# A change to a kernel

A Trainium2 kernel in Tile. Each change is traced through the code before it is run; then its result is given, and at the end why.

## The inputs

From the reference program:

~~~python
D_MODEL = 1024
BATCH = 1
SEQ = 512
DEPTH = 1
GRID_W = 64
CTX_LEN = 256
NA_HEADS = 8
NA_HEAD_DIM = 64
NA_WIN_ROWS = 8
NA_WIN_COLS = 16
GDN_HEADS = 4
GDN_HEAD_DIM = 128
GDN_CONV = 5
GDN_CHUNK = 64
D_FF = 2816
N_MOD = 9
ROPE_THETA = 10000.0
LN_EPS = 1e-6
NORM_EPS = 1e-6
DEEPNORM_ALPHA = (2 * DEPTH) ** 0.25
DEEPNORM_BETA = (8 * DEPTH) ** -0.25
NA_W = NA_HEADS * NA_HEAD_DIM
GDN_W = GDN_HEADS * GDN_HEAD_DIM
IN_SIZES = (NA_W, NA_W, NA_W, 3 * GDN_W, GDN_W, 2 * GDN_HEADS, 2 * GDN_HEADS, D_MODEL, D_MODEL)
kernel_name = 'hybrid_natten_gdn_macaron_dit_layer'
_drawn_inputs = setup_inputs
def setup_inputs(seed: int = 0) -> dict:
    key = jax.random.key(seed)
    ks = jax.random.split(key, 22)
    f32 = jnp.float32
    def nrm(k, shape, scale=1.0):
        return jax.random.normal(k, shape, f32) * scale
    n_in = sum(IN_SIZES)
    dt = jnp.exp(jax.random.uniform(ks[14], (DEPTH, 2, GDN_HEADS), f32, math.log(1e-3), math.log(1e-1)))
    return {
        'x': nrm(ks[0], (BATCH, SEQ, D_MODEL)),
        'c': nrm(ks[1], (BATCH, D_MODEL)),
        'ctx': nrm(ks[2], (BATCH, CTX_LEN, D_MODEL)),
        'c_ctx': nrm(ks[3], (D_MODEL,)),
        'w_ada': nrm(ks[4], (DEPTH, D_MODEL, N_MOD * D_MODEL), 0.5 * D_MODEL ** -0.5),
        'b_ada': nrm(ks[5], (DEPTH, N_MOD * D_MODEL), 0.02),
        'ln_g': 1.0 + nrm(ks[6], (DEPTH, 3, D_MODEL), 0.02),
        'ln_b': nrm(ks[7], (DEPTH, 3, D_MODEL), 0.02),
        'ffn1_w_in': nrm(ks[8], (DEPTH, D_MODEL, 2 * D_FF), D_MODEL ** -0.5),
        'ffn1_w_out': nrm(ks[9], (DEPTH, D_FF, D_MODEL), DEEPNORM_BETA * D_FF ** -0.5),
        'w_in': nrm(ks[10], (DEPTH, D_MODEL, n_in), D_MODEL ** -0.5),
        'na_rpb': nrm(ks[11], (DEPTH, NA_HEADS, 2 * NA_WIN_ROWS - 1, 2 * NA_WIN_COLS - 1), 0.1),
        'gdn_conv_w': nrm(ks[12], (DEPTH, GDN_CONV, 3 * GDN_W), GDN_CONV ** -0.5),
        'gdn_a_log': jnp.log(jax.random.uniform(ks[13], (DEPTH, 2, GDN_HEADS), f32, 1.0, 16.0)),
        'gdn_dt_bias': dt + jnp.log(-jnp.expm1(-dt)),
        'gdn_norm_w': 1.0 + nrm(ks[15], (DEPTH, GDN_HEAD_DIM), 0.02),
        'w_pa': nrm(ks[16], (DEPTH, NA_W, D_MODEL), NA_W ** -0.5),
        'w_pb': nrm(ks[17], (DEPTH, GDN_W, D_MODEL), GDN_W ** -0.5),
        'w_o': nrm(ks[18], (DEPTH, D_MODEL, D_MODEL), DEEPNORM_BETA * D_MODEL ** -0.5),
        'ffn2_w_in': nrm(ks[19], (DEPTH, D_MODEL, 2 * D_FF), D_MODEL ** -0.5),
        'ffn2_w_out': nrm(ks[20], (DEPTH, D_FF, D_MODEL), DEEPNORM_BETA * D_FF ** -0.5),
    }
def setup_inputs(seed=0):
    import zlib
    import numpy as np
    out = dict(_drawn_inputs(seed))
    spreads = {}
    factors = {'ctx': 5.743,
     'c_ctx': 3.452,
     'b_ada': 7.221,
     'na_rpb': 8.0,
     'gdn_a_log': 5.941,
     'gdn_dt_bias': 3.325,
     'gdn_norm_w': 8.0}
    for name, (base, spread) in spreads.items():
        noise = np.random.default_rng([zlib.crc32(name.encode()), seed]).standard_normal(out[name].shape)
        drawn = base * np.exp(spread * noise) if base else spread * noise
        out[name] = __import__('jax').numpy.asarray(drawn.astype(out[name].dtype))
    for name, factor in factors.items():
        out[name] = (out[name] * factor).astype(out[name].dtype)
    return out
~~~

## The kernel

This version passes the check below. Parts that the changes do not touch are left out, as marked.

~~~python
from contextlib import nullcontext
import math
from contextlib import ExitStack
import numpy as np
import concourse.bass as bass
import concourse.tile as tile
from concourse import mybir
F32 = mybir.dt.float32
F32R = mybir.dt.float32r
AF = mybir.ActivationFunctionType
ALU = mybir.AluOpType
AX = mybir.AxisListType.X
PSUM = bass.MemoryType.PSUM
DRAM = bass.MemoryType.DRAM
P = 128
D = 1024
KT = D // P
NX = 512
NCT = 256
# ... lines 20 to 36 left out
def _win_index():
    tiles, idx = [], {}
    for name, n in (("k", 4), ("v", 4), ("q", 4), ("va", 4), ("ka", 4), ("qa", 4), ("z", 4), ("ga", 8), ("gb", 8)):
        for m in range(n):
            idx[(name, m)] = len(tiles)
            tiles.append(SEC[name] + m * P)
    return tiles, idx
WIN_COLS, WIN_IDX = _win_index()
def body(ctx, tc, I, out, dbg=None):
    nc = tc.nc
    V, S, G, T = nc.vector, nc.scalar, nc.gpsimd, nc.tensor
# ... lines 48 to 59 left out
    def tl(p, shape, tag, bufs=1, dt=F32):
        uid[0] += 1
        return p.tile(list(shape), dt, name=f"{tag}_{uid[0]}", tag=tag, bufs=bufs)
# ... lines 63 to 67 left out
    dp, close_dp = pool("dp", space=DRAM)
# ... lines 69 to 76 left out
    bcol = tl(cp, [P, 72], "bcol")
    colx = tl(cp, [P, 72], "colx")
    colc = tl(cp, [P, 72], "colc")
    marks = {}
    def rsqrt_eps(sp, src, n, scale=None, eng=G):
        ve = tl(sp, [P, n], f"ve{n}", 4)
        if scale is None:
            marks["ve"] = eng.tensor_scalar(ve[:], src, EPS, None, op0=ALU.add).ins
        else:
            G.tensor_scalar(ve[:], src, scale, EPS, op0=ALU.mult, op1=ALU.add)
        rs = tl(sp, [P, n], f"rs{n}", 4)
        G.tensor_tensor(rs[:], ve[:], mhalf[:, 0:n], ALU.pow)
        return rs
    def ln_stats(sp, src):
        st = tl(sp, [P, 2, 6], "bst", 4)
        V.bn_stats(st[:, 0, :], src[:, 0:512])
        V.bn_stats(st[:, 1, :], src[:, 512:1024])
        mv = tl(sp, [P, 2], "bmv", 4)
        V.bn_aggr(mv[:], st[:])
        return mv, rsqrt_eps(sp, mv[:, 1:2], 1, eng=V)
    def ln_norm(sp, dst, src, act=False, eng=V):
        mv, rs = ln_stats(sp, src)
        if act:
            nb = tl(sp, [P, 1], "nb", 4)
            marks["nb"] = V.tensor_scalar(nb[:], mv[:, 0:1], rs[:, 0:1], -1.0, op0=ALU.mult, op1=ALU.mult).ins
            marks["y"] = S.activation(dst, src[:], AF.Identity, bias=nb[:, 0:1], scale=rs[:, 0:1]).ins
        else:
            eng.tensor_scalar(dst, src[:], mv[:, 0:1], rs[:, 0:1], op0=ALU.subtract, op1=ALU.mult)
    def split(src, hi, lo, behind=()):
        with tc.issue_after(behind[0]) if behind and behind[0] else nullcontext():
            S.copy(hi, src)
        with tc.issue_after(behind[1]) if behind else nullcontext():
            marks["lo"] = V.tensor_tensor(lo, src, hi.bitcast(F32), ALU.subtract).ins
    def to_u(tp, pp, xn, uh, ul, c0, scale, shift, tag="u32", behind=()):
        u32 = tl(tp, [P, KT, P], tag)
        for hb in range(2):
            ps = tl(pp, [P, 4, P], "ps", 8)
            for q in range(4):
                k = hb * 4 + q
                T.transpose(ps[:, q, :], xn[:, k * P:(k + 1) * P], ident)
            for q in range(4):
                k = hb * 4 + q
                S.activation(u32[:, k, :], ps[:, q, :], AF.Identity, bias=shift[:, k:k + 1], scale=scale[:, k:k + 1])
            ks = slice(hb * 4, hb * 4 + 4)
            split(u32[:, ks], uh[:, ks, c0:c0 + P], ul[:, ks, c0:c0 + P], behind)
        return u32
    class Stream:
        def __init__(self, wp, srcs, bufs, ahead):
            self.wp, self.srcs, self.bufs, self.ahead = wp, list(srcs), bufs, ahead
            self.q, self.i, self.extra, self.raw, self.behind = [], 0, {}, None, {}
        def fill(self, n):
            while len(self.q) < n and self.i < len(self.srcs):
                src, p, bufs, rp, rb = self.srcs[self.i], self.wp, self.bufs, self.wp, self.bufs
                if isinstance(src, tuple):
                    if src[1] not in self.extra:
                        return
                    p, bufs, rp, rb = self.extra[src[1]]
# ... lines 134 to 140 stand in the diff
                self.q.append((hi, lo))
                self.i += 1
        def get(self, ahead=None):
            self.fill((self.ahead if ahead is None else ahead) + 1)
            return self.q.pop(0)
    def mm3(ps, wh, wl, uh, ul, nk=KT):
        for k in range(nk):
            mm3k(ps, wh, wl, uh, ul, k, nk)
    def mm3k(ps, wh, wl, uh, ul, k, nk=KT):
        a, b = wh[:, k * P:k * P + P], wl[:, k * P:k * P + P]
        T.matmul(ps, a, uh[:, k, :], start=(k == 0), stop=False)
        T.matmul(ps, a, ul[:, k, :], start=False, stop=False)
        marks["mm"] = T.matmul(ps, b, uh[:, k, :], start=False, stop=(k == nk - 1)).ins
    def down(pp, ws, hs, ntt, kl, pre=(), between=None, after=None, pieces=0, post=(), n=None):
        banks = [[tl(pp, [P, 512], "ps", 8) for _ in range(2)] for _ in range(ntt)]
        done = [0] * ntt
        def one(i, t, wh, wl, cols=((0, 0, 512), (1, 0, 512)), first=None, last=None):
            hh, hl = hs[i]
            if first is None:
                first, last = done[t] == 0, done[t] == nk - 1
                done[t] += 1
            sl = slice(t * P, (t + 1) * P)
            for j, (a, b) in enumerate(((hh, wh), (hh, wl), (hl, wh))):
                for d, c0, c1 in cols:
                    T.matmul(banks[t][d][:, c0:c1], a[:, sl], b[:, d * 512 + c0:d * 512 + c1], start=first and j == 0, stop=last and j == 2)
# ... lines 166 to 171 left out
            if between:
                between(j)
        tail = list(post)
        if kl:
            ws.fill(kl)
            tail = [(i, ws.get(0)) for i in range(n - kl, n)] + tail
        if tail:
            for t in range(ntt):
                if pieces and t == ntt - 1:
                    n = 1024 // pieces
                    for c in range(0, 1024, n):
                        for j, (i, w) in enumerate(tail):
                            one(i, t, *w, ((c // 512, c % 512, c % 512 + n),), False, j == len(tail) - 1)
                    continue
                for j, (i, w) in enumerate(tail):
                    one(i, t, *w)
                    if after:
                        after(t, j, banks[t])
        return banks, tail
# ... lines 191 to 198 stand in the diff
        g = tl(p, [P, D], "lng")
        b = tl(p, [P, D], "lnb")
        nc.sync.dma_start(g[:], I["ln_g"][i:i + 1, :].broadcast_to([P, D]))
        nc.sync.dma_start(b[:], I["ln_b"][i:i + 1, :].broadcast_to([P, D]))
        return g, b
    def post_ln(sp, t, g, b):
        mv, rs = ln_stats(sp, t)
        V.scalar_tensor_tensor(t[:], t[:], mv[:, 0:1], g[:], op0=ALU.subtract, op1=ALU.mult)
        marks["x2"] = V.scalar_tensor_tensor(t[:], t[:], rs[:, 0:1], b[:], op0=ALU.mult, op1=ALU.add).ins
    def ffn_unit(tp, pp, A, B, uh, ul, n, hh, hl):
        pa = tl(pp, [P, n], "ps", 8)
        pb = tl(pp, [P, n], "ps", 8)
        mm3(pa[:], A[0], A[1], uh, ul)
        mm3(pb[:], B[0], B[1], uh, ul)
        glu(tp, pa, pb, n, hh, hl)
    gated_by = [None]
    def glu(tp, pa, pb, n, hh, hl):
        s = tl(tp, [P, NX], "fs", 2)
# ... lines 217 to 224 stand in the diff
        for d in range(2):
            T.matmul(ps[d][:], one_row[:], r[0:1, w, d * 512:(d + 1) * 512], start=True, stop=True)
# ... lines 227 to 233 stand in the diff
                raw = raw_of[0]()
# ... lines 235 to 241 stand in the diff
                V.scalar_tensor_tensor(col[:, sl], col[:, sl], float(sec % 3 == 1), bcol[:, sl], op0=ALU.add, op1=ALU.add)
                if (w, sec) in gates:
                    rows_due.append((col[:, sl], gates[(w, sec)]))
            yield
    def secs(col, s):
        return col[:, s * 8:s * 8 + 8]
    wp, close_wp = pool("w")
    WB = 2
    wx, close_wx = pool("w1x")
    cr, close_cr = pool("cr1")
    crow = tl(cr, [P, 2, D], "crow")
    N1 = 8
    N2 = NF - N1
    CX = 384
    L0, L1, K0, K1 = slice(0, CX), slice(CX, 2 * CX), slice(0, 4), slice(4, 8)
    up, close_up = pool("u1")
    tl(up, [P, 16], "gap")
    uh = tl(up, [P, KT, 2 * CX], "uh", 1, F32R)
    ul = tl(up, [P, KT, 2 * CX], "ul", 1, F32R)
# ... lines 261 to 265 left out
    tp, close_tp = pool("t1")
# ... lines 267 to 269 left out
    def raw1():
        raws[0] += 1
        k = raws[0] % 5
        return tl(tp, [P, D], "wr") if k == 0 else tl(tp, [P, D], "ra", 2) if k > 2 else tl(wp, [P, D], "wr", WB)
    def rows(w, ks):
        return [w[k * P:(k + 1) * P, :] for k in ks]
    def tok_src(kind, t):
        return I["x" if kind == "x" else "ctx"][t * P:(t + 1) * P, :]
    xn = {"x": [], "c": []}
    def modulate_k(pp, kind, k):
        w, col, c0, n = (0, colx, 0, NX) if kind == "x" else (1, colc, NX, NCT)
        for sec in range(2):
            raw = raw1()
            nc.sync.dma_start(raw[:], I["w_adaT"][sec * KT + k])
            dot_cols(tp, raw, crow[:, w], col, sec * 8 + k)
        for sec in range(2):
            s = sec * 8 + k
            V.scalar_tensor_tensor(col[:, s:s + 1], col[:, s:s + 1], float(sec), bcol[:, s:s + 1], op0=ALU.add, op1=ALU.add)
        ps = tl(pp, [P, n], "ps", PSB[0])
        for t, x_t in enumerate(xn[kind]):
            T.transpose(ps[:, t * P:(t + 1) * P], x_t[:, k * P:(k + 1) * P], ident)
        u32 = ur[k][:].rearrange("p a n -> p (a n)")[:, c0:c0 + n]
        S.activation(u32, ps[:], AF.Identity, bias=col[:, k:k + 1], scale=col[:, 8 + k:9 + k])
        split(u32, uh[:, k, c0:c0 + n], ul[:, k, c0:c0 + n])
    def order1():
        t = lambda fs: [I["up1"][2 * f + j] for f in fs for j in range(2)]
        dn = lambda a, b: rows(I["dn1"], range(a, b))
        o = t(range(F0, N1)) + t(range(N1)) + dn(0, N1) + dn(0, N1 - 2)
        return [(w, "x") if j % 3 == 1 else w for j, w in enumerate(o)]
    def h_x():
        h = tl(hxp, [P, 2, NX], "hx", N1, F32R)
        return h[:, 0], h[:, 1]
    def h_c():
# ... lines 303 to 310 stand in the diff
    for t in range(4):
        x_t = tl(st0, [P, D], f"x{t}")[:]
        (nc.scalar if t % 2 else nc.sync).dma_start(x_t, tok_src("x", t))
        xn["x"].append(x_t)
    nc.scalar.dma_start(ident, I["ident"])
    spread_crow(pp0, crow, 0)
    for x_t in xn["x"]:
        ln_norm(tp, x_t, x_t, act=True)
    nc.sync.dma_start(bcol[:], I["b_col"])
    w0, acc0 = [], []
    raw0 = [tl(tp, [P, 3, 512], "s")[:].rearrange("p a n -> p (a n)")[:, 0:D], tl(hxp, [P, 2, NX], "hx", N1, F32R)[:].rearrange("p a n -> p (a n)").bitcast(F32)]
    def start_f(f):
        for j in range(2):
            raw = raw0[j]
            nc.sync.dma_start(raw, I["up1"][2 * f + j])
            if 2 * f + j < 3:
                hi, lo = [(tl(wp, [P, D], n, WB, F32R) if 2 * f + j < 2 else tl(wx, [P, D], n, 1, F32R))[:] for n in ("wh", "wl")]
            else:
                hi, lo = [tl(hxp, [P, 2, NX], "hx", N1, F32R)[:].rearrange("p a n -> p (a n)") for _ in range(2)]
            split(raw, hi, lo)
            w0.append((hi, lo))
            acc0.append(tl(pp0, [P, NX], "acc", 2 * F0))
    def start_mm(i, k):
        (wh, wl), ps, sl = w0[i], acc0[i][:], slice(k * P, (k + 1) * P)
        T.matmul(ps, wh[:, sl], uxh[:, k, :], start=(k == 0), stop=False)
        T.matmul(ps, wh[:, sl], uxl[:, k, :], start=False, stop=False)
        T.matmul(ps, wl[:, sl], uxh[:, k, :], start=False, stop=(k == KT - 1))
# ... lines 338 to 345 left out
    for f in range(F0):
        hx.append(h_x())
        glu(tp, acc0[2 * f], acc0[2 * f + 1], NX, *hx[-1])
    close_pp0()
    PSB[0] = 8
    pp, close_pp = pool("pp1", space=PSUM)
    ws = Stream(wp, order1(), WB, 1)
    ws.raw = raw1
    ws.extra["x"] = (wx, 1, None, 0)
    spread_crow(pp, crow, 1)
    for t in range(2):
        raw = raw1()
        nc.sync.dma_start(raw[:], tok_src("c", t))
        xn["c"].append(tl(st0, [P, D], f"x{t}")[:])
        ln_norm(tp, xn["c"][t], raw, act=True)
    gates = {k: tl(dp, [8, P], "gate")[:] for k in ((0, 2), (1, 2), (0, 5), (0, 8))}
    ada_tp, ada_raw, rows_due = [tp], [raw1], []
    ada = ada_gen(ada_tp, ada_raw, crow)
    def rows_out(p, tag, bufs):
        while rows_due:
            to_row(tl(p, [P, 512], tag, bufs)[0:8, 0:P], pp, *rows_due.pop(0))
    def ada_step(n=1, behind="lo"):
        marks["dot"] = marks[behind]
        for _ in range(n):
            next(ada, None)
    for f in range(F0, N1):
        hx.append(h_x())
# ... lines 373 to 379 stand in the diff
        for o, i0, i1 in ((a, b, a), (b, d, b), (d, d, a), (c, c, d)):
            V.tensor_tensor(o, i0, i1, ALU.subtract)
        split(b, uh[:, k, L1], ul[:, k, L1])
        for i, t in ((5, a), (6, d), (4, c)):
            trow[i, k] = r = row_tile(F32R)
            split(t, r[:, 0], r[:, 1])
    close_st0()
    hcp, close_hcp = pool("hc1", "right")
# ... lines 388 to 401 stand in the diff
        def __init__(self, f):
            self.f, self.w = f, {}
            self.ra, self.rb = tl(tp, [P, D], "ra", 2), tl(wp, [P, D], "wr", WB)
            nc.sync.dma_start(self.ra[:], I["up1"][2 * f])
            nc.sync.dma_start(self.rb[:], I["up1"][2 * f + 1])
        def keep(self, src, hi, lo, ns):
            split(src, hi, lo)
            for j, n in enumerate(ns):
                c = slice(512 * j, 512 * j + 512)
                self.w[n] = hi[:, c], lo[:, c]
        def prep_a(self):
            self.keep(self.ra[:], tl(wx, [P, D], "wh", 1, F32R)[:], tl(wx, [P, D], "wl", 1, F32R)[:], (1, 2))
        def prep_s(self):
            s, rb = sraw[0], self.rb
            V.tensor_tensor(s[:, 0:512], rb[:, 0:512], rb[:, 512:], ALU.add)
            V.tensor_tensor(s[:, 512:D], s[:, 0:512], self.ra[:, 0:512], ALU.subtract)
            self.keep(s[:, 0:D], tl(wp, [P, D], "wh", WB, F32R)[:], tl(wp, [P, D], "wl", WB, F32R)[:], (5, 6))
        def prep_3(self):
            s = sraw[0]
            V.tensor_tensor(s[:, D:], self.ra[:, 512:], s[:, 512:D], ALU.subtract)
            self.keep(s[:, D:], tl(tp, [P, 512], "fs", 2, F32R)[:], tl(tp, [P, 512], "fs", 2, F32R)[:], (3,))
# ... lines 423 to 426 left out
        def product(self, i):
            ps = tl(pp, [P, CX], "ps", 8)
# ... lines 429 to 435 left out
        def run(self, r):
# ... lines 437 to 457 left out
            marks["h"] = V.tensor_tensor(c1[:], c1[:], c2[:], ALU.mult).ins
            nc.gpsimd.dma_start(hd[self.f - N1].rearrange("p (a n) -> p a n", a=2), c1[:])
            if r:
                r.prep_b()
    sraw = [tl(tp, [P, 3, 512], "s")[:].rearrange("p a n -> p (a n)")]
    g = []
    def load_g(w):
        g[:] = [tl(tp, [P, 512], "fs", 2) for _ in range(2)]
        row = gates[(w, 2)].rearrange("k p -> (k p)")[None]
        for d in range(2):
            nc.sync.dma_start(g[d][:], row[:, d * 512:(d + 1) * 512].broadcast_to([P, 512]))
    for kind, n, hs in (("x", 4, hx), ("c", 2, hc)):
        if kind == "c":
            load_g(1)
        banks, tail = down(pp, ws, hs, n, 2 if kind == "x" else 0, tail if kind == "c" else (), between=t_sums if kind == "x" else None)
        if kind == "c":
            fs = [Seven(N1), Seven(N1 + 1)]
            fs[0].prep_a()
            fs[0].prep_s()
        for t in range(n):
            xr = tl(hxp, [P, 2, NX], "hx", N1, F32R)[:].rearrange("p a n -> p (a n)").bitcast(F32)
            nc.sync.dma_start(xr, tok_src(kind, t))
            tmp = tl(tp, [P, D], "adap")
            for d in range(2):
                sl = slice(d * 512, (d + 1) * 512)
                V.tensor_tensor(tmp[:, sl], banks[t][d][:], g[d][:], ALU.mult)
                V.scalar_tensor_tensor(xr[:, sl], xr[:, sl], ALPHA, tmp[:, sl], op0=ALU.mult, op1=ALU.add)
            nc.gpsimd.dma_start(accd[t + 4 * (kind == "c")], xr)
# ... lines 486 to 490 left out
    hd = tl(dp, [N2, P, 2 * CX], "hd")
    parts = [[row_tile(F32) for _ in range(2)], [tl(sgp, [P, 2, CX], f"c{i}") for i in range(2)]]
    whole = {n: (uh[:, ks, ns], ul[:, ks, ns]) for n, ks, ns in ((1, K0, L0), (2, K1, L0), (3, K1, L1), (7, K0, L1))}
    moved = {i: [(whole[i][0][:, k], whole[i][1][:, k]) if i in whole else (trow[i, k][:, 0], trow[i, k][:, 1]) for k in range(4)] for i in range(1, 8)}
    raws2 = [0]
    def raw2():
        raws2[0] += 1
        return tl(tp, [P, D], "wr") if raws2[0] % 2 else tl(sgp, [P, D], "wr")
    ada_raw[0] = raw2
    fs[0].prep_3()
    fs[0].prep_b()
    for f in range(N2):
        fs[f].run(fs[f + 1] if f + 1 < N2 else None)
        if f + 2 < N2:
            fs.append(Seven(N1 + f + 2))
        ada_step(ADA2[f], "h")
    close_sg()
    close_tp()
# ... lines 509 to 533 stand in the diff
    def u2(p, pp, kind, t, y):
        uh, ul, col = (uxh, uxl, colx) if kind == "x" else (uch, ucl, colc)
        to_u(p, pp, y, uh, ul, t * P, secs(col, 4), secs(col, 3))
    wp2, close_wp2 = pool("w1b")
    NT = 4
    o = rows(I["dn1"], range(N1, NF - NT))
    o = [(w, "x") if j % 3 == 2 else w for j, w in enumerate(o)] + [(w, "tail") for w in rows(I["dn1"], range(NF - NT, NF))]
    o += [(w, "x") if j % 3 == 2 else w for j, w in enumerate(rows(I["dn1"], range(N1, NF - KL1)), len(o))]
    ws = Stream(wp, o, WB, 1)
    ws.extra = {"x": (wx, 1, wp, WB), "tail": (wp2, NT, wp, WB)}
    hx, hc = [], []
    def h_load(t, src):
        nc.sync.dma_start(t[:, 1].bitcast(F32), src)
        split(t[:, 1].bitcast(F32), t[:, 0], t[:, 1])
        return t[:, 0], t[:, 1]
    def h_split(n):
        while len(hx) < min(n, N2):
            hx.append(h_load(tl(hxp, [P, 2, NX], "hx", NHX, F32R), hd[len(hx), :, 0:NX]))
    def h_split_c(n):
        while len(hc) < min(n, N2):
            hc.append(h_load(tl(hcp, [P, 2, NCT], "hc", N2, F32R), hd[len(hc), :, NX:]))
# ... lines 555 to 563 stand in the diff
    for _ in ada:
        pass
    close_ad()
    close_hxp()
    ux, close_ux = pool("u2x", "right")
    uc, close_uc = pool("u2c", "right")
    fc, close_fc = pool("fc", "right")
    uxh = tl(ux, [P, KT, NX], "uxh", 1, F32R)
    uxl = tl(ux, [P, KT, NX], "uxl", 1, F32R)
    uch = tl(uc, [P, KT, NCT], "uch", 1, F32R)
# ... lines 574 to 581 stand in the diff
    x1c = [tl(fc, [P, D], f"x1c{t}") for t in range(2)]
    for t in range(2):
        nc.gpsimd.dma_start(x1c[t][:], accd[4 + t])
# ... lines 585 to 594 stand in the diff
    for h in range(4):
        order += [("ab", 0)] * (h == 2) + [("q", h), ("k", h), ("v", h), ("ka", h), ("va", h)]
    FILLS = [(n, 0) for n in ("qa", "ka", "va")] + [(n, m) for m in range(8) for n in ("ga", "gb")]
    FILLS += [(n, m) for m in range(1, 4) for n in ("qa", "ka", "va")]
    order += FILLS
    order += [(n, m) for n in ("pb", "pa") for m in range(8)]
    src = [I["wab"] if n == "ab" else I["w" + n][m] if n in ("pa", "pb") else I["win"][WIN_IDX[(n, m)]] for n, m in order]
    ws2 = Stream(wp, [(w, "a") if j < 24 and j % 3 == 2 else w for j, w in enumerate(src)], WB, 2)
    ws2.fill(2)
    close_wp2()
    close_lp()
    close_hcp()
    close_accp()
    close_cr()
    close_wx()
    pm, PMB = pp, ["ps", 8]
    kcd = tl(dp, [4, P, NCT], "kcd")
    vcd = tl(dp, [4, P, 2, P], "vcd")
    obd = tl(dp, [4, P, NX], "obd")
    zd, qad, kad, vad = [tl(dp, [4, P, NX], n) for n in ("zd", "qad", "kad", "vad")]
    gcd = tl(dp, [48, P], "gcd")[:]
    gad = tl(dp, [8, P, NX], "gad")
    gbd = tl(dp, [8, P, NX], "gbd")
# ... lines 618 to 632 left out
    def fill_spill(p, name, m, dst, parts=1):
# ... lines 634 to 640 left out
        if name == "qa":
            S.activation(t[:].rearrange("p (b r c) -> p r b c", b=4, c=16), px[:].rearrange("p (r b c) -> p r b c", b=4, c=16), AF.Copy, scale=0.125)
        elif name in ("ka", "va"):
            S.copy(t[:], px[:])
        else:
            S.activation(t[:], px[:], AF.Tanh, scale=0.5)
# ... lines 647 to 652 left out
    nc.sync.dma_start(nw[:, 0:1], I["norm_w"])
    cst = tl(gd, [P, C_U], "cst")
    nc.sync.dma_start(cst[:], I["cst"][:, 0:C_U])
# ... lines 656 to 669 left out
    nc.sync.dma_start(sums[:], I["cst"][:, C_U:C_N])
    dtb = tl(ga_, [P, 8], "dtb")
    nc.sync.dma_start(dtb[:], I["dt_bias"].broadcast_to([P, 8]))
    aex = tl(ga_, [P, 8], "aex")
    nc.sync.dma_start(aex[:], I["a_log"].broadcast_to([P, 8]))
    cw = tl(ga_, [P, 12, 5], "cw")
    nc.sync.dma_start(cw[:], I["conv_w"])
    rope = tl(ga_, [P, 2, 4, P], "rope")
    nc.sync.dma_start(rope[:], I["rope"])
# ... lines 679 to 683 left out
    def decay():
# ... lines 685 to 691 left out
        ps = tl(pg, [P, 2, 6, 16], "pg", 5)
# ... lines 693 to 696 left out
        for d in range(2):
            S.activation(beta[:, d], ps[:, d, :, 8 + 4 * d:12 + 4 * d], AF.Exp, scale=-1.0)
# ... lines 699 to 724 left out
        ps = tl(pg, [P, 2, 24], "pg", 5)
# ... lines 726 to 730 left out
        row = tl(ga_, [48, P], "row")
        S.copy(row[:], pt[:])
        nc.sync.dma_start(gcd, row[:])
        ps = tl(pg, [P, 2, 24], "pg", 5)
# ... lines 735 to 742 left out
    def conv(px, pc, j):
# ... lines 744 to 750 left out
        S.activation(C[:, lo:], R[:, lo:772], AF.Copy, scale=cw[:, j, 0:1])
# ... lines 752 to 756 left out
        ps = tl(pg, [P, n, P], "pg", 5)
# ... lines 758 to 760 left out
    def l2n(ps, dst, n):
        sq = tl(ga_, [P, 4, P], "sq", 2)
        S.activation(sq[:, 0:n], ps[:], AF.Square)
        ss = tl(ga_, [P, 4], "ss", 2)
        V.tensor_reduce(ss[:, 0:n], sq[:, 0:n], AX, ALU.add)
        rs = rsqrt_eps(ga_, ss[:, 0:n], n)
        V.tensor_tensor(dst, ps[:], rs[:, :, None].to_broadcast([P, n, P]), ALU.mult)
# ... lines 768 to 781 left out
        ps = to_tok(C, 0, 2)
        l2n(ps, ktok[h][:, 0:2], 2)
        ps = to_tok(C, 260, 4)
# ... lines 785 to 800 left out
    def unit_q(h):
        C = conv(win_x(win_w("q", h)), None, h)
        yield
        ps = to_tok(C, 260, 4)
# ... lines 805 to 808 left out
        ps = tl(pg, [P, 4, P], "pg", 5)
        for t in range(4):
            T.transpose(ps[:, t, :], kn[:, t, :], ident)
        S.activation(qT[h][:], ps[:], AF.Copy, scale=128.0 ** -0.5)
    def unit_kc(m):
        pc = win_c(win_w("ka", m))
        c = tl(ga_, [P, NCT], "vsc", 2)
        S.copy(c[:], pc[:])
        nc.sync.dma_start(kcd[m], c[:])
        yield
    def unit_vc(m):
        pc = win_c(win_w("va", m))
        c = tl(ga_, [P, NCT], "vsc", 2)
        S.copy(c[:], pc[:])
        yield
        ps = tl(pg, [P, 2, P], "pg", 5)
        for q in range(2):
            T.transpose(ps[:, q, :], c[:, q * P:(q + 1) * P], ident)
        t = tl(ga_, [P, 2, P], "vcs")
        V.tensor_copy(t[:], ps[:])
        nc.sync.dma_start(vcd[m], t[:])
    ys = []
    for m in range(4):
# ... lines 832 to 838 stand in the diff
    u2(fc, pp, "c", 0, ys[0])
    next(units[0])
    with tc.issue_after(marks["mm"]):
        T.matmul(tl(pp, [P, 512], "ps", 8)[:, 0:64], uxh[:, 0, 0:P], uxh[:, 0, 0:64], start=True, stop=True)
    u2(fc, pp, "c", 1, ys[1])
    close_fc()
    close_pp()
    pm, close_pm = pool("pm", space=PSUM)
    pg, close_pg = pool("pg", space=PSUM)
    PMB[:] = "pm", 3
    for j in range(1, len(units) + 4):
        for lag in (0, 1, 4):
            if 0 <= j - lag < len(units):
                next(units[j - lag], None)
    close_ga()
    close_wa()
    ws.ahead = 1
    close_uc()
    close_pg()
# ... lines 858 to 868 left out
    def mm(*a, **k):
        last[0] = T.matmul(*a, **k).ins
    def mt(*a):
        last[0] = T.transpose(*a).ins
# ... lines 873 to 879 left out
    def turn(kind, i):
        due[0] += RATE[kind][i]
        while due[0] >= 1:
            due[0] -= 1
            with tc.issue_after(last[0]):
# ... lines 885 to 887 left out
    kqd = tl(dp, [2, 2, 2, P, 512], "kqd")[:]
# ... lines 889 to 960 left out
    def inverse(bi, st, rd, Bts):
# ... lines 962 to 977 left out
        py = tl(pgq, [P, 4, 32], "pi", 2)
# ... lines 979 to 997 left out
        for b, r in enumerate(blk):
# ... lines 999 to 1001 left out
            S.activation(Tt[q, sysm(b), r], p1[q], AF.Copy, scale=-1.0)
        hb = [slice(0, 64), slice(64, 128)]
        py = tl(pgq, [P, 4, 64], "pi", 2)
# ... lines 1005 to 1017 left out
        for b in range(2):
            S.activation(Tt[hb[1 - b], sysm(b), hb[b]], p1[hb[1 - b]], AF.Copy, scale=-1.0)
# ... lines 1020 to 1025 left out
    def scan_step(p, s, Tt, At, Sst):
# ... lines 1027 to 1029 left out
        if Sst is not None:
# ... lines 1031 to 1037 left out
            rs = [r[:, m] for m in range(4)]
        else:
            rs = [vtok[2 * p + i][:, c] for (d, c, i) in mats]
        pv = tl(pgq, [P, 4, P], "pc", 2)
        for m in range(4):
            mm(pv[:, m, :], Tt[m], rs[m], start=True, stop=True)
# ... lines 1044 to 1047 left out
        if s < 5:
            kt = tl(gq, [P, 4, P], "ktail")
            for m, (d, c, i) in enumerate(mats):
                S.activation(kt[:, m], ktok[2 * p + i][:, c], AF.Copy, scale=etg[:, d, s, 2 * p + i:2 * p + i + 1])
# ... lines 1052 to 1080 left out
    def gdn_out(p):
        oacc = oaccs[p]
        for t2 in range(2):
            o = oacc[:, 2 * t2:2 * t2 + 2].rearrange("p t i c -> p (t i) c")
            sq = tl(gq, [P, 4, P], "r", 2)
            S.activation(sq[:], o, AF.Square)
            ss = tl(gq, [P, 4], "ss", 2)
            V.tensor_reduce(ss[:], sq[:], AX, ALU.add)
            rs = rsqrt_eps(gq, ss[:], 4, 1.0 / 128.0)
            V.tensor_tensor(o, o, rs[:, :, None].to_broadcast([P, 4, P]), ALU.mult)
        for i in range(2):
# ... lines 1092 to 1095 left out
            S.activation(o, ps[:].rearrange("p t c -> p (t c)"), AF.Copy, scale=nw[:, 0:1])
# ... lines 1097 to 1099 left out
    def grams(bi):
        bd = tl(dp, [16 * MSTR], f"bd{bi}")[:]
        rds[bi] = tl(dp, [64, 1024], f"rd{bi}")[:]
# ... lines 1103 to 1134 left out
    def att_load(p, m):
        qk = []
        for n, c, src in (("qa", NX, qad), ("ka", NX, kad), ("kc", NCT, kcd)):
            hi, lo = tl(p, [P, c], n + "h", 1, F32R), tl(p, [P, c], n, 1, F32R)
            nc.sync.dma_start(lo[:].bitcast(F32), src[m])
            S.copy(hi[:], lo[:].bitcast(F32))
            G.tensor_tensor(lo[:], lo[:].bitcast(F32), hi[:].bitcast(F32), ALU.subtract)
            qk.append((hi[:], lo[:]))
        bias = tl(p, [P, 3, 2, 256], "bias")
        nc.sync.dma_start(bias[:], I["na_bias"][:, :, 2 * m:2 * m + 2, :].rearrange("t p h k -> p t h k"))
# ... lines 1145 to 1150 left out
        return *qk, bias, w
# ... lines 1152 to 1190 left out
    def attend(m, qa, ka, kc, bias, w, between):
# ... lines 1192 to 1195 left out
        for b in range(4):
# ... lines 1197 to 1203 left out
            between(m, b, last.ins)
            V.tensor_tensor(sc[:, :, 0:256], sc[:, :, 0:256], bias[:, (0, 1, 1, 2)[b]], ALU.add)
            nm = tl(na_, [P, 2], "nm", 4)
            V.tensor_reduce(nm[:], sc[:], AX, ALU.max, negate=True)
            pr = tl(na_, [P, 2, 512], "pr", 2)
            sm = tl(na_, [P, 2], "sm", 4)
            for i in range(2):
                S.activation(pr[:, i], sc[:, i], AF.Exp, bias=nm[:, i:i + 1], accum_out=sm[:, i:i + 1])
# ... lines 1212 to 1214 left out
            for i in range(2):
                pt = tl(pg, [P, 4, P], "pt", 2)
                for q in range(4):
                    T.transpose(pt[:, q, :], pr[:, i, q * P:(q + 1) * P], ident)
                pT = tl(na_, [P, 4, P], "pT", 4)
                S.copy(pT[:], pt[:])
                pts.append(pT)
# ... lines 1222 to 1252 left out
        ps = tl(pm, [P, NX], *PMB)
# ... lines 1254 to 1257 left out
    def between(m, b, scores):
        if m == 3:
            wso.fill(b + 1)
        if (m, b) in SLOTS:
            with tc.issue_after(scores):
# ... lines 1263 to 1265 left out
    for m in range(4):
        if m == 3:
# ... lines 1268 to 1271 left out
            wso = Stream(wp, [(w, k) if k else w for w, k in zip(rows(I["w_o"], range(KT)), ("b", "b", "b", "b", "o", "o", "o", ""))], WB, 1)
# ... lines 1273 to 1284 left out
    NH = 4
# ... lines 1286 to 1292 left out
        gt, ps = gated("pa", gad, m, oah, oal)
# ... lines 1294 to 1298 left out
    pp, close_pp = pool("pp3", space=PSUM)
    x2d = tl(dp, [4, P, D], "x2d")
# ... lines 1301 to 1305 left out
    lp, close_lp = pool("l3")
    gx = tl(lp, [P, D], "gx")
    bcast_row(gx, gates[(0, 5)])
    lng, lnb = load_ln(lp, 1)
    def finish2(t, banks):
        x2 = tl(lp, [P, D], "xr", 2)
        nc.gpsimd.dma_start(x2[:], x1d[t])
        for d in range(2):
            sl = slice(d * 512, (d + 1) * 512)
            h = tl(lp, [P, 512], "h1")
            V.tensor_tensor(h[:], banks[d][:], gx[:, sl], ALU.mult)
            V.scalar_tensor_tensor(x2[:, sl], x2[:, sl], ALPHA, h[:], op0=ALU.mult, op1=ALU.add)
        post_ln(lp, x2, lng, lnb)
        if "x2" in dbg:
            nc.sync.dma_start(dbg["x2"][t * P:(t + 1) * P, :], x2[:])
        y = tl(lp, [P, D], "y1", 2)
        ln_norm(lp, y[:], x2, act=True)
        nc.scalar.dma_start(x2d[t], x2[:])
        return y
    u32s = {}
    def u3(t, y):
        u32s[t] = to_u(lp if t < 3 else lp2, pp, y, uxh, uxl, t * P, secs(colx, 7), secs(colx, 6),
                       behind=(None, norms[3]["ve"]) if t == 2 else ())
    def u3_sums():
        lo, hi = slice(0, 4), slice(4, 8)
        us = []
        for t in (2, 3):
            sl = slice((t - 2) * P, (t - 1) * P)
            a, b = tl(lp, [P, D], "y1", 2)[:].rearrange("p (k c) -> p k c", k=KT), u32s[t]
            V.tensor_tensor(a, uxh[:, :, sl].bitcast(F32), uxl[:, :, sl].bitcast(F32), ALU.add)
            for o, i0, i1 in ((a[:, lo], b[:, lo], a[:, lo]), (b[:, lo], b[:, hi], b[:, lo]), (b[:, hi], b[:, hi], a[:, lo]), (a[:, hi], a[:, hi], b[:, hi])):
                V.tensor_tensor(o, i0, i1, ALU.subtract)
            us.append((sl, a, b))
        for sl, a, b in us:
            for src, (h, l) in ((a, t14), (b[:], t32)):
                split(src, h[:, :, sl], l[:, :, sl])
    ys, norms = [], []
    def after(t, j, banks):
        if j == KT - 1:
            ys.append(finish2(t, banks))
            norms.append(dict(marks))
        if t > 1 and j == JU:
            u3(t - 2, ys[t - 2])
    JU, FU = 2, (1, 3)
    down(pp, wso, [(yh[:, k], yl[:, k]) for k in range(KT)], 4, KT, after=after)
# ... lines 1351 to 1361 left out
    src = [I["up2"][i] for i in range(2 * NH)]
    ws = Stream(wp, [(w, key(j)) if key(j) else w for j, w in enumerate(src)], WB, 2)
    ws.extra = {"b": (wb, 4, wp, WB), "c": (wc, 2, wp, WB)}
    ws.behind = {j: (norms[t]["y"], norms[u][m]) for j, t, u, m in ((2, 1, 2, "nb"), (3, 1, 2, "nb"), (4, 2, 3, "x2"), (5, 2, 3, "x2"), (6, 2, 3, "nb"), (7, 2, 3, "nb"))}
    def h2(p, n):
        hs.append((tl(p, [P, NX], "hh", n, F32R), tl(p, [P, NX], "hl", n, F32R)))
# ... lines 1368 to 1370 left out
    for i in range(2):
        sl = slice(256 * i, 256 * i + 256)
        for f, h in enumerate(hh0):
            if i == 0:
                w0.append((ws.get(), ws.get(2 * NH - 2 - 2 * f)))
                if f in FU:
                    u3(2 + FU.index(f), ys[2 + FU.index(f)])
            ffn_unit(lp, pp, *w0[f], uxh[:, :, sl], uxl[:, :, sl], 256, h[0][:, sl], h[1][:, sl])
            if i and f == 0:
                with tc.issue_after(gated_by[0]):
# ... lines 1381 to 1384 left out
    tp, close_tp = pool("t2")
    sw, close_sw = pool("sw")
    def blocks(f):
        ra, rb = tl(wp, [P, D], "wr", WB), tl(sw, [P, D], "rb", 2)
        nc.sync.dma_start(rb[:], I["up2"][2 * f + 1])
        nc.sync.dma_start(ra[:], I["up2"][2 * f])
        a11, a12, a21, a22 = ra[:, 0:512], ra[:, 512:1024], rb[:, 0:512], rb[:, 512:1024]
        s, sl, sh = [tl(sw, [P, 3, 512], n, b, d) for n, b, d in (("s", 1, F32), ("sl", 2, F32R), ("sh", 2, F32R))]
# ... lines 1393 to 1399 left out
        split(s[:, 0], sh[:, 0], sl[:, 0])
        split(s[:, 1:], sh[:, 1:], sl[:, 1:])
        split(rb[:], bh[:], bl[:])
        S_ = lambda j: (sh[:, j], sl[:, j])
# ... lines 1404 to 1416 left out
    def seven(w):
        sn = tl(tp, [P, 4, 256], "sn", 2)
        def made(i):
            ps = tl(pp, [P, 256], "ps", 8)
# ... lines 1421 to 1436 left out
    def whole():
# ... lines 1438 to 1440 left out
        hs.append(hc.pop(0))
        return hs[-1]
    def plain(f):
        w = []
        for j, (rp, rn, p, n) in enumerate(((wp, "wr", wp, ("wh", "wl")), (sw, "rb", sw, ("bh", "bl")))):
            raw = tl(rp, [P, D], rn, 2)
            nc.sync.dma_start(raw[:], I["up2"][2 * f + j])
            w.append([tl(p, [P, D], x, 2, F32R) for x in n])
            split(raw[:], *[x[:] for x in w[-1]])
        return w
    def eight(w):
        pa, pb = tl(pp, [P, NX], "ps", 8), tl(pp, [P, NX], "ps", 8)
        mm3(pa[:], *w[0], uxh, uxl)
        mm3(pb[:], *w[1], uxh, uxl)
        s = tl(tp, [P, 2 * NX], "sn", 2)
        S.activation(s[:, 0:NX], pa[:], AF.Silu)
        V.tensor_tensor(whole(), s[:, 0:NX], pb[:], ALU.mult)
    take = lambda f: (eight, plain(f)) if (f - NH) % 6 == 5 else (seven, blocks(f))
    ready = [take(NH), take(NH + 1)]
    for f in range(NH, NF):
        do, w = ready.pop(0)
        do(w)
        if f + 2 < NF:
            ready.append(take(f + 2))
    close_sw()
    close_tp()
    close_up2()
    close_up()
    wd, close_wd = pool("w5")
# ... lines 1470 to 1477 stand in the diff
    hs[NH:] = []
# ... lines 1479 to 1484 stand in the diff
        h = tl(lp, [P, D], "h4", 2)
        n, m = (512, D) if t < 3 else (D // PIECES, 512)
        st = tl(lp, [P, PIECES, 6], "bst", 4)
        x2 = tl(lp, [P, D], "x2", 2)
        nc.sync.dma_start(x2[:], x2d[t])
        for i, c in enumerate(range(0, D, n)):
            sl = slice(c, c + n)
            V.tensor_tensor(h[:, sl], banks[t][c // 512][:, c % 512:c % 512 + n], gx[:, sl], ALU.mult)
            V.scalar_tensor_tensor(h[:, sl], x2[:, sl], ALPHA, h[:, sl], op0=ALU.mult, op1=ALU.add)
            V.bn_stats(st[:, i, :], h[:, sl])
        mv = tl(lp, [P, 2], "bmv", 4)
        V.bn_aggr(mv[:], st[:, 0:D // n])
        rs = rsqrt_eps(lp, mv[:, 1:2], 1, eng=V)
        for c in range(0, D, m):
            sl = slice(c, c + m)
            V.scalar_tensor_tensor(h[:, sl], h[:, sl], mv[:, 0:1], lng[:, sl], op0=ALU.subtract, op1=ALU.mult)
        for c in range(0, D, m):
            sl = slice(c, c + m)
            V.scalar_tensor_tensor(h[:, sl], h[:, sl], rs[:, 0:1], lnb[:, sl], op0=ALU.mult, op1=ALU.add)
            nc.sync.dma_start(out[t * P:(t + 1) * P, sl], h[:, sl])
# ... lines 1505 to 1548 left out
def layout(inputs):
# ... lines 1550 to 1557 left out
    a["w_adaT"] = g["w_ada"][0].T.reshape(9 * KT, P, D)
# ... lines 1559 to 1581 left out
def kernel(**inputs):
# ... lines 1583 to 1585 left out
    arrays, I = {}, {}
    for name, a in layout(inputs).items():
        arrays[f"in_{name}_dram"] = a
        I[name] = nc.dram_tensor(f"in_{name}_dram", a.shape, mybir.dt.from_np(a.dtype), kind="ExternalInput").ap()
    out = nc.dram_tensor("out_0_dram", (NX, D), F32, kind="ExternalOutput").ap()
    with tile.TileContext(nc, schedule_with_timeline_sim=True) as tc:
        with ExitStack() as ctx:
            body(ctx, tc, I, out)
    r = _run(nc, [arrays], core_ids=[0])
    return r.results[0]["out_0_dram"].reshape(1, NX, D)
~~~

## The check

Each version is built for the chip and then run in the instruction-level simulator with its race detector on. The run must end, and the outputs must be finite and agree with the reference within bounds. A version can fail by a data race, a semaphore race, a deadlock, NaN or inf, wrong values, a read of memory that it has not written, or a refusal by the build. The simulator fills memory that was never written with NaN and refuses most reads of bytes that still belong to an earlier tile. Tile gives a tile its slot at its first write; tiles of one tag take their slots in the order in which the code first writes them, while other ready work may be reordered; a deadlock over slots is found when the kernel is built. The race detector takes semaphore waits and drains, with what follows from them, as order. Queue order serves between TensorE's matmuls and transposes, except in the row-tile case below; on another engine it does not order a compute instruction's write after an earlier compute instruction's read, whatever the distance. It also counts as data races, when nothing orders them, two engines on one PSUM bank and 32-partition quadrant, reads included; two matmuls from different row tiles of one tiling mode into one bank and quadrant; and two Pool instructions in which different Q7 cores both read or both write the same 16 partitions, the cores being counted from each operand's start partition. A wait on an engine's compute instruction covers its earlier compute instructions. Most reads of SBUF or PSUM bytes last written under another tensor's name are refused, padding included.

## Change 1, to the kernel above

~~~diff
--- before.py
+++ after.py
@@ -134,7 +134,7 @@
                     src = src[0]
                 c = src.shape[-1]
                 raw = self.raw() if self.raw else tl(rp, [P, D], "wr", rb)
-                nc.sync.dma_start(raw[:, 0:c], src)
+                marks["raw"] = nc.sync.dma_start(raw[:, 0:c], src).ins
                 hi = tl(p, [P, D], "wh", bufs, F32R)
                 lo = tl(p, [P, D], "wl", bufs, F32R)
                 split(raw[:, 0:c], hi[:, 0:c], lo[:, 0:c], self.behind.get(self.i, ()))
@@ -191,8 +191,8 @@
     def to_row(t, pp, cols, row):
         ps = tl(pp, [8, P], "ps", 8)
         T.transpose(ps[:], cols, ident)
-        S.activation(t, ps[:], AF.Copy, scale=0.5)
-        nc.sync.dma_start(row, t)
+        S.activation(t[:], ps[:], AF.Copy, scale=0.5)
+        nc.sync.dma_start(row, t[:])
     def bcast_row(dst, row):
         nc.sync.dma_start(dst[:], row.rearrange("k p -> (k p)")[None].broadcast_to([P, D]))
     def load_ln(p, i):
@@ -217,8 +217,8 @@
         S.activation(s[:, 0:n], pa[:], AF.Silu)
         gated_by[0] = V.tensor_tensor(s[:, 0:n], s[:, 0:n], pb[:], ALU.mult).ins
         split(s[:, 0:n], hh[:, 0:n], hl[:, 0:n])
-    def dot_cols(tp, raw, crow, col, c):
-        pr = tl(tp, [P, D], "adap")
+    def dot_cols(tp, raw, crow, col, c, alone=False):
+        pr = raw if alone else tl(tp, [P, D], "adap")
         V.scalar_tensor_tensor(pr[:], raw[:], 1.0, crow, op0=ALU.mult, op1=ALU.mult, accum_out=col[:, c:c + 1])
     def spread_crow(pp, r, w):
         ps = [tl(pp, [P, 512], "ps", PSB[0]) for _ in range(2)]
@@ -227,7 +227,7 @@
         for d in range(2):
             S.activation(r[:, w, d * 512:(d + 1) * 512], ps[d][:], AF.Silu)
     def ada_gen(tps, raw_of, crow):
-        for sec in range(2, 9):
+        for sec in range(2, 8):
             which = [(0, colx)] + ([(1, colc)] if sec < 5 else [])
             sl = slice(sec * 8, sec * 8 + 8)
             for k in range(KT):
@@ -235,7 +235,7 @@
                 nc.sync.dma_start(raw[:], I["w_adaT"][sec * KT + k])
                 with tc.issue_after(marks["dot"]):
                     for w, col in which:
-                        dot_cols(tps[0], raw, crow[:, w], col, sec * 8 + k)
+                        dot_cols(tps[0], raw, crow[:, w], col, sec * 8 + k, sec > 4)
                 if k < KT - 1:
                     yield
             for w, col in which:
@@ -303,8 +303,8 @@
         h = tl(hcp, [P, 2, NCT], "hc", N1, F32R)
         return h[:, 0], h[:, 1]
     F0, KC, KL1, KL2 = 3, 2, 6, 6
-    ADA2 = (2,) * 10 + (1, 1, 1, 0)
-    ADA3 = (3, 3, 3, 3, 3, 3, 2, 2)
+    ADA2 = (2, 1, 2, 1, 2, 1, 2, 2, 2, 2, 2, 2, 2, 2)
+    ADA3 = (2, 2, 2, 2, 2, 2, 2, 2)
     PSB = [2]
     pp0, close_pp0 = pool("pp0", space=PSUM)
     nc.scalar.dma_start(crow[0:1], I["c_row"])
@@ -373,7 +373,7 @@
         ffn_unit(tp, pp, ws.get(), ws.get(), uxh, uxl, NX, *hx[-1])
         for k in range(KC * (f - F0), min(KC * (f - F0 + 1), KT)):
             modulate_k(pp, "c", k)
-    ada_step(2)
+        ada_step(1 + (f == N1 - 1))
     trow = {}
     def sums(k):
         a, b, c, d = ur[k][:, 0], ur[k][:, 1], ur[k + 4][:, 0], ur[k + 4][:, 1]
@@ -388,14 +388,17 @@
     for f in range(N1):
         hc.append(h_c())
         ffn_unit(tp, pp, ws.get(), ws.get(), uch, ucl, NCT, *hc[-1])
-        ada_step(f < 6)
+        ada_step(f in (0, 2))
     rows_out(tp, "fs", 2)
     accd = tl(dp, [6, P, D], "accd")
+    sild = tl(dp, [1, D], "sild")
+    nc.gpsimd.dma_start(sild[:], crow[0:1, 0])
     def t_sums(j):
         if j < 4:
             with tc.issue_after(marks["lo"]):
                 sums(j)
-        ada_step()
+        else:
+            ada_step()
         if j == 0:
             load_g(0)
     class Seven:
@@ -509,25 +512,39 @@
     close_up()
     accp, close_accp = pool("acc1")
     accx = [tl(accp, [P, D], f"ax{t}") for t in range(4)]
-    for t in range(4):
-        nc.gpsimd.dma_start(accx[t][:], accd[t])
     hcp, close_hcp = pool("hc1")
     lp, close_lp = pool("l1")
     gx = tl(lp, [P, D], "g")
     bcast_row(gx, gates[(0, 2)])
     x1d = tl(dp, [4, P, D], "x1d")
     def evac1(p, banks, acc, out, g):
+        out_sum, nm = tl(p, [P, 2], "os", 6), tl(p, [P, 1], "nm", 6)
         for d in range(2):
             sl = slice(d * 512, (d + 1) * 512)
             h = tl(p, [P, 512], "h1", 2)
             V.tensor_tensor(h[:], banks[d][:], g[:, sl], ALU.mult)
-            V.tensor_tensor(out[:, sl], h[:], acc[:, sl], ALU.add)
-    def finish1(p, kind, t, h):
-        post_ln(p, h, lng, lnb)
+            V.scalar_tensor_tensor(out[:, sl], h[:], 1.0, acc[:, sl], op0=ALU.mult, op1=ALU.add, accum_out=out_sum[:, d:d + 1])
+        V.tensor_scalar(nm[:], out_sum[:, 0:1], out_sum[:, 1:2], -1.0 / D, op0=ALU.add, op1=ALU.mult)
+        return nm
+    def spread(p, src, nm):
+        sq = tl(p, [P, D], "sq")
+        ss = tl(p, [P, 1], "ss", 4)
+        S.activation(sq[:], src[:], AF.Square, bias=nm[:, 0:1], accum_out=ss[:, 0:1])
+        return rsqrt_eps(p, ss[:, 0:1], 1, 1.0 / D)
+    def finish1(p, kind, t, h, nm):
+        rs = spread(p, h, nm)
+        V.scalar_tensor_tensor(h[:], h[:], nm[:, 0:1], lng[:], op0=ALU.add, op1=ALU.mult)
+        s = tl(p, [P, 1], "s1", 4)
+        V.scalar_tensor_tensor(h[:], h[:], rs[:, 0:1], lnb[:], op0=ALU.mult, op1=ALU.add, accum_out=s[:, 0:1])
         if f"x1{kind}" in dbg:
             nc.sync.dma_start(dbg[f"x1{kind}"][t * P:(t + 1) * P, :], h[:])
+        nm = tl(p, [P, 1], "nm", 4)
+        V.tensor_scalar(nm[:], s[:], -1.0 / D, None, op0=ALU.mult)
+        rs = spread(p, h, nm)
+        nb = tl(p, [P, 1], "nb", 4)
+        V.tensor_tensor(nb[:], nm[:], rs[:], ALU.mult)
         y = tl(p, [P, D], "y1", 2)
-        ln_norm(p, y[:], h, act=True)
+        S.activation(y[:], h[:], AF.Identity, bias=nb[:, 0:1], scale=rs[:, 0:1])
         if kind == "x":
             nc.scalar.dma_start(x1d[t], h[:])
         return y
@@ -555,9 +572,12 @@
     def h_next(j):
         h_split(j + 7)
         h_split_c(2 * j + 2)
+        if j > 3:
+            with tc.issue_after(marks["raw"]):
+                nc.sync.dma_start(accx[j - 4][:], accd[j - 4])
         ada_step(ADA3[j])
     ad, close_ad = pool("ada1")
-    ada_tp[0], ada_raw[0] = ad, lambda: tl(ad, [P, D], "wr", 2)
+    ada_tp[0], ada_raw[0] = ad, lambda: tl(ad, [P, D], "wr", 4)
     h_split(4)
     bx, tail = down(pp, ws, hx, 4, KL1, between=h_next, n=N2)
     h_split_c(N2)
@@ -574,8 +594,7 @@
     ucl = tl(uc, [P, KT, NCT], "ucl", 1, F32R)
     tl(uc, [P, 16], "gap")
     lng, lnb = load_ln(fc, 0)
-    for t in range(4):
-        evac1(lp, bx[t], accx[t], accx[t], gx)
+    nms = [evac1(lp, bx[t], accx[t], accx[t], gx) for t in range(4)]
     rows_out(lp, "h1", 2)
     gc = tl(lp, [P, D], "g")
     bcast_row(gc, gates[(1, 2)])
@@ -585,10 +604,10 @@
     def between(j):
         if j in FIN1:
             t = FIN1.index(j)
-            u2(fc, pp, "x", t, finish1(fc, "x", t, accx[t]))
+            u2(fc, pp, "x", t, finish1(fc, "x", t, accx[t], nms[t]))
     def after(t, j, banks):
         if j == NT - 1:
-            evac1(lp, banks, x1c[t], x1c[t], gc)
+            nms.append(evac1(lp, banks, x1c[t], x1c[t], gc))
     FIN1 = (0, 2, 5, 8)
     down(pp, ws, hc, 2, 0, tail[:-NT], between, after, post=tail[-NT:], n=N2)
     order = [("z", m) for m in range(4)]
@@ -832,7 +851,7 @@
         for _ in fill_spill(ga_, "z", m, zd):
             pass
         if m > 1:
-            ys.append(finish1(fc, "c", len(ys), x1c[len(ys)]))
+            ys.append(finish1(fc, "c", len(ys), x1c[len(ys)], nms[4 + len(ys)]))
     units = []
     for h in range(4):
         units += [decay()] * (h == 2) + [unit_q(h), unit_k(h), unit_v(h), unit_kc(h), unit_vc(h)]
@@ -1470,8 +1489,8 @@
     hd, close_hd = pool("h3")
     lp, close_lp = pool("l4")
     gx = tl(lp, [P, D], "gx")
-    bcast_row(gx, gates[(0, 8)])
     lng, lnb = load_ln(lp, 2)
+    arow = tl(lp, [P, D], "arow")
     ws = Stream(wp, [(w, "d") if j % 6 > 1 else w for j, w in enumerate(rows(I["dn2"], range(NF)))], WB, 2)
     ws.extra = {"d": (wd, 4, wp, WB)}
     raw = hs[NH:]
@@ -1479,6 +1498,19 @@
     def between(j):
         for h in raw[2 * j:2 * j + 2]:
             split(h, *[t[:] for t in h2(hd, 13)])
+        if j == 4:
+            nc.sync.dma_start(arow[:], sild.broadcast_to([P, D]))
+        if 4 < j < 13:
+            c = 59 + j
+            raw8 = tl(lp, [P, D], "x2", 2)
+            with tc.issue_after(marks["raw"]):
+                nc.sync.dma_start(raw8[:], I["w_adaT"][c])
+            dot_cols(lp, raw8, arow[:], colx, c, True)
+        if j == 13:
+            V.tensor_tensor(colx[:, 64:72], colx[:, 64:72], bcol[:, 64:72], ALU.add)
+            V.tensor_scalar(colx[:, 64:72], colx[:, 64:72], 0.5, None, op0=ALU.mult)
+            nc.scalar.dma_start(gates[(0, 8)].rearrange("k p -> p k"), colx[:, 64:72])
+            nc.scalar.dma_start(gx[:], gates[(0, 8)].rearrange("k p -> (k p)")[None].broadcast_to([P, D]))
     PIECES = 2
     banks, _ = down(pp, ws, hs, 4, KL2, between=between, pieces=PIECES, n=NF)
     for t in range(4):
~~~

### Trace

1. The diff, hunk by hunk.
- `Stream.fill`: the raw DMA is recorded as `marks["raw"]`.
- `to_row`: `t` becomes `t[:]`.
- `dot_cols`: with `alone` the product goes into `raw`, not tag `adap`.
- `ada_gen`: sections 2 to 7 instead of 2 to 8, with `alone` for sections above 4.
- `ADA2`, `ADA3` and the `ada_step` calls are redistributed.
- New DRAM tile `sild` gets `crow[0:1, 0]`.
- `accx` loads move into `h_next`, on the sync queue.
- `evac1` yields `nm` in its own pool; new `spread`; `finish1` rewritten without `post_ln` and `ln_norm`.
- `ad` tag `wr` has 4 buffers.
- `nms` collects six `nm` tiles; `finish1` takes them in `between` and in the z loop.
- Last phase: `arow`, the section 8 dots, and `gx` loaded at `j == 13`.

2. Is section 2 complete before `rows_out(tp, "fs", 2)`? One section takes 8 `next` calls, and the eighth runs k = 7 and appends to `rows_due`. The x loop runs f = 3..7: 1+1+1+1+2 = 6. The c loop adds f = 0 and f = 2, giving 8. The eighth call thus falls at f = 2, before `rows_out`, so `gates[(0,2)]` and `gates[(1,2)]` are written before `load_g` reads them.

3. Does the rest finish? `t_sums` steps at j = 4, 5, if six trips run: 10 in all. `ADA2` sums to 9 + 16 = 25, giving 35. 6 sections need 48, so 13 remain; `ADA3` offers 16, and `for _ in ada: pass` drains any left. Step 35 lies in section 6, so pool `ad` sees only `alone` dots and no `adap`: 4 × 4 KiB there against 3 × 4 KiB before. The whole total cannot be formed.

4. Is `alone` right? Sections 5 to 7 have `which = [(0, colx)]`, one dot per raw, so overwriting `raw` spoils no second dot. The output equals the first input element for element, both in SBUF on VectorE. The accumulator sums, as the multiplying form already relies on.

5. `to_row`: the argument is a slice of a tile, and a slice is indexed again elsewhere (`src[:]` in `ln_norm` with `x_t`). Nothing changes.

6. `accx`: `if j > 3` loads `accx[j - 4]`, j = 4..7, so tiles 0..3 each once. Could the edge to `marks["raw"]` close a cycle? That DMA precedes it in the code, on the same queue, and `accx` has its own tags. `evac1` reads `accx` after the `down` call. The data dependency from `accd` is tracked.

7. `evac1` arithmetic. For d = 0, 1 the output is `h + acc`, with its sum in `out_sum[:, d]`; `nm` is (s0 + s1)·(−1/1024), minus the mean. Tags `os` and `nm` have 6 buffers, for 4 x tiles and 2 c tiles, so no `nm` is recycled within the pool. `[P, 1]` scalars are legal for VectorE.

8. `finish1` arithmetic. `spread` squares `h + nm` on ScalarE with `accum_out`, then GpSimd computes (ss/D + EPS)^−0.5; no PSUM operand. Then `(h + nm) * lng`, then `* rs + lnb` with sum `s`. The second pass gives `nb = nm·rs`, and `y = rs·h + nb`. Two layer norms, as before. `marks["x2"]`, `"nb"`, `"y"` and `"ve"` are no longer set here, but `finish2` sets all four before `norms.append(dict(marks))`.

9. Where do the `nm` tiles live, and until when? `nms = [evac1(lp, ...) ...]` and `nms.append(evac1(lp, banks, x1c[t], x1c[t], gc))` give `p = lp`, so all six are in pool `l1`. The four x tiles are consumed in `between` at j = 0, 2, 5, 8, inside the `down` call, while `lp` is open. That closes for x.

For c, `after` makes `nms[4]` and `nms[5]` at the end of that `down`. Then come `ws2.fill(2)`, `close_wp2()`, `close_lp()`, `close_hcp()`, `close_accp()`, `close_cr()`, `close_wx()`. Only afterwards does the z loop run `finish1(fc, "c", len(ys), x1c[len(ys)], nms[4 + len(ys)])`, at m = 2 with `nms[4]` and at m = 3 with `nms[5]`.

10. Is the read covered by anything? `x1c`, `sq` and `lng` are in `fc`, open until `close_fc()`; `nm` is not. Before, `finish1` derived its statistics from `h` in `fc`, so nothing of `l1` was needed past `close_lp()`. Between the close and the read, the code fills `nw`, `cst`, `sums`, `rope`, `cw` and more in pools `gd` and `ga_`, and z spills in `ga_`. Their opening lines are left out, so exact overlap cannot be shown, but `acc1`, `hc1`, `l1`, `w1x` and `cr1` were all given up together and the new pools need room. `S.activation(sq[:], src[:], AF.Square, bias=nm[:, 0:1], ...)` and the V operation with `nm[:, 0:1]` then read storage given back.

Could it survive? If the release waited for these late readers, and the scheduler hoisted them ahead of the new writes, it might; finish1 for c depends on `fc`, `nm` and `mhalf`. If the new writes had to come first, a build-time deadlock would be the face. The printed lines fix neither; on their order the bytes belong to another pool.

11. The last phase. j = 5..12 gives c = 64..71, matching section 8; `raw8` shares tag `x2` with the later x2 tiles, in code order, each freed by its dot. At j = 13, `bcol` is added and 0.5 applied, as `to_row` did; `colx[p, 64+k]` goes to `gate[k, p]`. n − kl = 22 − 6 = 16 trips reach j = 13. `gx` is written before the evacuation reads it.

12. `sild`: `crow[0:1, 0]` holds the Silu row of w = 0 before the DMA. `sild.broadcast_to` is called on a tile without `[:]`, where other lines index first; whether that builds is not visible. The element-wise gate DMA is slow, one descriptor per element, not wrong.

13. Weighing: counts, arithmetic and section 8 hold. The fault is in steps 9 and 10: `nms[4]` and `nms[5]` are read after `close_lp()`. The forecast is a refused read of bytes given to another tile; a deadlock or build refusal is next, and a pass remains possible through hoisting.

Verdict before the run: it reads memory that it has not written, or goes out of bounds (chance of passing: 25 in 100).

### Result

The version passed the check.

## Why change 1 passed

A near version deadlocked:

~~~text
DeadlockException: Deadlock detected!
Tile x2_2653_14945 (needed by I-14946, InstDMACopy from kernel.py::1520) is waiting for a slot of tag 'x2' of pool 'l4' (bufs=2); all of that tag's slots are held by x2_2641_14907, x2_2647_14926.
Tile ps_2620_14672 (needed by I-14673, InstMatmult from kernel.py::193) is waiting for a slot of tag 'ps' of pool 'pp3' (bufs=8); all of that tag's slots are held by ps_2519_14133, ps_2520_14134, ps_2521_14135, ps_2522_14136, ps_2523_14137, ps_2524_14138, ps_2525_14139, ps_2526_14140.
If the tiles on a line above must be live at the same time, raise bufs= for their tag or give some of them another tag.
[cut]
~~~

From that version to this one:

~~~diff
--- before.py
+++ after.py
@@ -1509,6 +1509,7 @@
         if j == 13:
             V.tensor_tensor(colx[:, 64:72], colx[:, 64:72], bcol[:, 64:72], ALU.add)
-            to_row(tl(lp, [8, P], "row8"), pp, colx[:, 64:72], gates[(0, 8)])
-            bcast_row(gx, gates[(0, 8)])
+            V.tensor_scalar(colx[:, 64:72], colx[:, 64:72], 0.5, None, op0=ALU.mult)
+            nc.scalar.dma_start(gates[(0, 8)].rearrange("k p -> p k"), colx[:, 64:72])
+            nc.scalar.dma_start(gx[:], gates[(0, 8)].rearrange("k p -> (k p)")[None].broadcast_to([P, D]))
     PIECES = 2
     banks, _ = down(pp, ws, hs, 4, KL2, between=between, pieces=PIECES, n=NF)
~~~

The risky place is `if j == 13` in the last phase, where `gx` is built while `down` holds its accumulators. `banks = [[tl(pp, [P, 512], "ps", 8) for _ in range(2)] for _ in range(ntt)]` with `ntt` = 4 makes eight `ps` tiles, equal to the tag's 8 slots and, per the Trainium skill's PSUM page, to the eight banks of a partition. They are freed only by the evacuation, which multiplies by `gx[:, sl]`.

The near version built `gx` through `to_row`, whose `ps = tl(pp, [8, P], "ps", 8)` is a ninth tile. The message shows that cycle: `ps_2620_14672`, needed by the InstMatmult I-14673, waits while `ps_2519_14133` to `ps_2526_14140` hold all eight. That transpose must precede `gx`, and `gx` precedes every release. The waiting `x2_2653_14945` is likely the third token's load, behind two evacuations stuck on `gx`.

This version scales `colx[:, 64:72]` on VectorE, writes it to the gate with `rearrange("k p -> p k")` and reads it back broadcast, so no PSUM slot is asked for. Both DMAs are on `nc.scalar`. The Trainium skill's DMA page says a queue does not order a DMA that reads what an earlier one wrote; here Tile tracks the dependency, and the race detector found none missing.

On a chip. No chip run of this version is shown, and a pass in the simulator leaves that open.

The trace in hindsight. Step 11 visited the deciding lines and closed them on arithmetic: "`gx` is written before the evacuation reads it". It never counted `ps` slots there, so it missed why `to_row` was avoided. The printed `banks` line with `ntt` = 4 gives eight of eight.

Steps 9 and 10 gave the failure. They traced `nms[4]` and `nms[5]` correctly to pool `l1`, read after `close_lp()`, but assumed that closing a pool in the code gives its bytes away before later readers. Tile's release of a tile depends on all of its accessors, those reads included. The c `finish1` needs `fc`, the two `nm` tiles and the stored sums, none of them shown to wait on tiles that would take that space, so no cycle is shown either. Step 10 admitted that survival, and step 13 still ranked a refused read first. The passing version keeps these late reads, and the run refused none.

Step 12 left `sild.broadcast_to` without `[:]` open; the build accepted it.

To carry over. When a step is moved inside a `down` whose result tiles take every slot of the `ps` tag, check whether it asks for another `ps` tile and whether the evacuation that frees those slots needs its result. A read written after a pool's close is not by itself a stale read, since a tile's release depends on all its accessors.
